# A change to a kernel

A Trainium2 kernel in Tile for eight cores. Each change is traced through the code before it is run; then its result is given, and at the end why.

## The inputs

From the reference program:

~~~python
D_MODEL = 1024
BATCH = 1
SEQ = 512
DEPTH = 1
HEAD_DIM = 64
MIX_WIDTH = D_MODEL
RWKV_WIDTH = MIX_WIDTH // 2
FOX_WIDTH = MIX_WIDTH - RWKV_WIDTH
RWKV_HEADS = RWKV_WIDTH // HEAD_DIM
FOX_HEADS = FOX_WIDTH // HEAD_DIM
DECAY_LORA = 64
AAA_LORA = 64
GATE_LORA = 128
RWKV_IN = 3 * RWKV_WIDTH + DECAY_LORA + AAA_LORA + GATE_LORA
FOX_IN = 3 * FOX_WIDTH + FOX_HEADS
IN_WIDTH = RWKV_IN + FOX_IN
RWKV_SPLITS = [RWKV_WIDTH, 2 * RWKV_WIDTH, 3 * RWKV_WIDTH,
               3 * RWKV_WIDTH + DECAY_LORA, 3 * RWKV_WIDTH + DECAY_LORA + AAA_LORA]
FOX_SPLITS = [FOX_WIDTH, 2 * FOX_WIDTH, 3 * FOX_WIDTH]
Q_BLOCK = 128
N_EXPERTS = 32
TOP_K = 4
D_FF = D_MODEL
MOE_BLOCK = 128
SWIGLU_ALPHA = 1.702
SWIGLU_LIMIT = 7.0
RMS_EPS = 1e-5
RWKV_GN_EPS = 64e-5
kernel_name = "hymba_rwkv7_fox_moe_layer"
~~~

The reference program's inputs, by name, type and shape, before any split over the cores:

~~~text
x: bfloat16 [1, 512, 1024]
attn_norm_g: bfloat16 [1, 1024]
w_in: bfloat16 [1, 1024, 3336]
rwkv_mu: bfloat16 [1, 1792]
rwkv_w0: bfloat16 [1, 512]
rwkv_w_up: bfloat16 [1, 64, 512]
rwkv_a0: bfloat16 [1, 512]
rwkv_a_up: bfloat16 [1, 64, 512]
rwkv_g_up: bfloat16 [1, 128, 512]
rwkv_k_k: bfloat16 [1, 512]
rwkv_k_a: bfloat16 [1, 512]
rwkv_r_k: bfloat16 [1, 8, 64]
rwkv_ln_w: bfloat16 [1, 512]
rwkv_ln_b: bfloat16 [1, 512]
fox_f_bias: bfloat16 [1, 8]
fox_out_g: bfloat16 [1, 512]
w_out: bfloat16 [1, 1024, 1024]
ffn_norm_g: bfloat16 [1, 1024]
router_w: bfloat16 [1, 1024, 32]
router_b: bfloat16 [1, 32]
expert_w1: bfloat16 [1, 32, 1024, 2048]
expert_b1: bfloat16 [1, 32, 2048]
expert_w2: bfloat16 [1, 32, 1024, 1024]
expert_b2: bfloat16 [1, 32, 1024]
final_norm_g: bfloat16 [1024]
~~~

## The kernel

This version passes the check below. Parts that the changes do not touch are left out, as marked.

~~~python
import numpy as np
from concourse import bass, mybir
F32 = mybir.dt.float32
F16 = mybir.dt.float16
BF = mybir.dt.bfloat16
I32 = mybir.dt.int32
AF = mybir.ActivationFunctionType
OP = mybir.AluOpType
AX = mybir.AxisListType
GROUPS = [list(range(8))]
CAP = 96
SCALE_LN = 2.0 ** 30
DEC = float(np.exp(-0.5))
def input_shard_spec():
    m = ("core_a", "core_b", "hbm")
    return {
        "rwkv_w0": (None, m),
        "rwkv_w_up": (None, None, m),
        "rwkv_a0": (None, m),
        "rwkv_a_up": (None, None, m),
        "rwkv_g_up": (None, None, m),
        "rwkv_k_k": (None, m),
# ... lines 23 to 32 left out
def kernel(tc, ins, outs):
    nc = tc.nc
    V, A, G, PE, SP = nc.vector, nc.scalar, nc.gpsimd, nc.tensor, nc.sync
    out = outs[0]
    LO, HI = slice(0, 64), slice(64, 128)
    const = tc.alloc_tile_pool(name="const", bufs=1)
    wp = tc.alloc_tile_pool(name="wp", bufs=8)
    psum = tc.alloc_tile_pool(name="ps", bufs=7, space=bass.MemoryType.PSUM)
    def bank(shape, dt=F32, name="bk"):
        return psum.tile(shape, dt, tag="b", name=name)
    wbank = psum.tile([128, 512], F32, tag="warm", bufs=1, name="wbank")
    def warm(lhsT, rhs, n=1):
        sz = rhs.free_size() if hasattr(rhs, "free_size") else rhs.shape[-1]
        m = lhsT.shape[-1]
        for _ in range(n):
            i = PE.matmul(wbank[0:m, 0:sz], lhsT, rhs, start=True, stop=True)
        return i
    def wslot(shape, dt=BF, name="ws"):
        return wp.tile(shape, dt, tag="w", name=name)
    def ct(shape, dt, name):
        return const.tile(shape, dt, name=name)
    def act(o, i, f, **kw):
        return A.activation(o, i, f, **kw)
# ... lines 56 to 63 left out
    NR = 16
# ... lines 65 to 71 left out
    FX = 1792
# ... lines 73 to 75 left out
    A.dma_start(out=agr[:], in_=ins["attn_norm_g"][0:1, :].rearrange("o (k c) -> (o k) c", c=128))
    SP.dma_start(out=w_sb[:, :, 256:512], in_=wsrc[:, :, 1536:1792])
    mu = ins["rwkv_mu"]
    A.dma_start(out=prow[3:5, :], in_=mu[0:1, 1536:1792].rearrange("o (g c) -> (o g) c", c=128))
# ... lines 80 to 82 left out
    SP.dma_start(out=pr3[0:3, 0, :], in_=mu3[:, bass.ds(pid * 64, 64)])
    SP.dma_start(out=pr3[0:3, 1, :], in_=mu3[:, bass.ds(pid * 64, 64)])
    for dst, base in ((128, 512), (0, 0), (576, 1024), (512, FX), (640, FX + 512), (768, FX + 1024)):
        SP.dma_start(out=w_sb[:, :, dst:dst + 64], in_=wsrc[:, :, bass.ds(pid * 64 + base, 64)])
    with nc.allow_non_contiguous_dma(reason="one gate column"):
        SP.dma_start(out=w_sb[:, :, 832:833], in_=wsrc[:, :, bass.ds(pid + (FX + 1536), 1)])
# ... lines 89 to 111 left out
    eps_rms = ct([128, 1], F32, "eps_rms")
# ... lines 113 to 117 left out
    for _ in range(22):
# ... lines 119 to 124 left out
    pool_a = tc.alloc_tile_pool(name="pa", bufs=1)
    def f32t(name):
        return pool_a.tile([128, 512], F32, tag="F", bufs=11, name=name)
    def h16t(name, dt=F16):
        return pool_a.tile([128, 512], dt, tag="H", bufs=15, name=name)
    def half(name, dt=F16):
        return pool_a.tile([128, 256], dt, tag="Q", bufs=10, name=name)
# ... lines 132 to 136 left out
    for b in range(4):
        lr = pool_a.tile([128, 1], F32, tag="lr", bufs=4, name="lr")
# ... lines 139 to 166 left out
    msk = pool_a.tile([128, 4, 128], BF, name="msk")
# ... lines 168 to 208 left out
    def proj(c):
        p = bank([128, 512], F32, f"pu{c}")
        for k in range(8):
            last_mm[0] = PE.matmul(p[:], w_sb[:, k, c * 128:(c + 1) * 128], hT[:, k, :], start=k == 0, stop=k == 7)
        return p
    def shift(p, mc, name, hs=slice(0, 128)):
        u = f32t(name)
        act(u[hs, :], p[hs, :], AF.Identity, scale=omu[hs, mc:mc + 1])
        V.scalar_tensor_tensor(u[hs, 1:512], p[hs, 0:511], pc[hs, mc:mc + 1], u[hs, 1:512], op0=OP.mult, op1=OP.add)
        return u
    def recip1p(e, o, hs=slice(0, 128)):
        V.tensor_scalar(e[hs, :], e[hs, :], 1.0, 2.0 ** 62, op0=OP.add, op1=OP.min)
        act(e[hs, :], e[hs, :], AF.Ln)
        act(o[hs, :], e[hs, :], AF.Exp, scale=-1.0)
# ... lines 223 to 265 left out
    WC = pool_a.tile([128, 4], F32, name="WC")
# ... lines 267 to 269 left out
    AR = pool_a.tile([128, 4, 2, 128], F32, name="AR")
# ... lines 271 to 273 left out
    KB = f32t("KB")
# ... lines 275 to 277 left out
    KE = f32t("KE")
    V.tensor_mul(KE[:], KB[:], E2[:])
    u_v = shift(p_vq, 2, "u_v", HI)
    qT = pool_a.tile([128, 512], F16, name="qT")
    kT = pool_a.tile([128, 512], F16, name="kT")
# ... lines 283 to 291 left out
    fl = pool_a.tile([128, 4], F32, name="fl")
    V.tensor_scalar(fl[:], pvt[:, :, 64], fb[:], None, op0=OP.add)
    fa = pool_a.tile([128, 4], F32, name="fa")
    act(fa[:], fl[:], AF.Abs)
    act(fa[:], fa[:], AF.Exp, scale=-1.0)
    act(fa[:], fa[:], AF.Ln, bias=1.0)
    lf = pool_a.tile([128, 4], F32, name="lf")
    V.scalar_tensor_tensor(lf[:], fl[:], 0.0, fa[:], op0=OP.min, op1=OP.subtract)
    fv = pool_a.tile([128, 4, 64], F16, name="fv")
    act(fv[:], pvt[:, :, 0:64], AF.Copy)
    p_fk = proj(5)
    act(kT[LO, :], p_fk[LO, :], AF.Copy)
    p_gl = proj(3)
    ptt = bank([1, 4], F32, "ptt")
    PE.matmul(ptt[:], ones32[:, 0:1], lf[:], start=True, stop=True)
    tsc = pool_a.tile([1, 4], F32, name="tsc")
    V.tensor_tensor_scan(tsc[:], ones32[0:1, 0:4], ptt[:], 0.0, op0=OP.mult, op1=OP.add)
    V.tensor_add(lf[0:1, 1:4], lf[0:1, 1:4], tsc[0:1, 0:3])
    for _ in range(3):
        wi = warm(w_sb[:, 0, 384:512], hT[:, 0, :], 1)
        tc.add_manual_dep(wi.ins, last_mm[0].ins.name, mybir.DependencyInfo(mybir.DependencyClass.NoSync, mybir.DependencyReason.DATA) if hasattr(mybir.DependencyClass, "NoSync") else mybir.DependencyInfo(mybir.DependencyClass.Sync, mybir.DependencyReason.DATA), reason="after the projections")
    kbe = h16t("kbe")
    V.tensor_mul(kbe.rearrange("p (c t) -> p c t", c=4), KE.rearrange("p (c t) -> p c t", c=4), WC[:].unsqueeze(2).to_broadcast([128, 4, 128]))
    va = h16t("va")
    act(va[LO, :].rearrange("p (c t) -> p c t", c=4), AR[LO, :, 0, :], AF.Copy)
    act(va[HI, :], u_v[HI, :], AF.Copy)
    rho16 = h16t("rho16")
    G.tensor_copy(rho16[LO, :].rearrange("p (c t) -> p c t", c=4), AR[LO, :, 1, :])
    NT = h16t("NT")
    N_ = h16t("N_")
    EnT = h16t("EnT")
    BT = h16t("BT")
    DT = h16t("DT")
    def as3(t):
        return t.rearrange("p (c t) -> p c t", c=4)
# ... lines 327 to 330 left out
    paes = []
    for hv in range(2):
        pae = bank([128, 2, 2, 128], F32, "pae")
        for j in range(2):
            c = 2 * hv + j
            PE.matmul(pae[:, j].rearrange("p a t -> p (a t)"), KE[HI, c * 128:(c + 1) * 128], AR[HI, c, :, :].rearrange("p a t -> p (a t)"), start=True, stop=True)
        paes.append(pae)
    bd_ev = [None, None]
    def nt_half(hv):
        V.tensor_mul(as3(NT)[:, 2 * hv:2 * hv + 2, :], paes[hv][:, :, 0, :], mAE[:, 0, :].unsqueeze(1).to_broadcast([128, 2, 128]))
    def en_half(hv):
        V.tensor_mul(as3(EnT)[:, 2 * hv:2 * hv + 2, :], paes[hv][:, :, 1, :], mAE[:, 1, :].unsqueeze(1).to_broadcast([128, 2, 128]))
    def bc4(m, n=4):
        return m[:].unsqueeze(1).to_broadcast([128, n, 128])
    tok = pool_a.tile([128, 4, 256], F16, name="tok")
    def tokens(hv):
        pt = bank([128, 2, 256], F32, "pt")
        for j in range(2):
            c = 2 * hv + j
            PE.matmul(pt[:, j, 0:128], va[:, c * 128:(c + 1) * 128], cmat[:], start=True, stop=True)
            PE.matmul(pt[:, j, 128:256], kbe[:, c * 128:(c + 1) * 128], sgn[:], start=True, stop=True)
        return lambda: act(tok[:, 2 * hv:2 * hv + 2, :], pt[:], AF.Copy)
    XB = h16t("XB")
    def pairs_bd(hv):
        pbd = bank([128, 2, 2, 128], F32, "pbd")
        for j in range(2):
            c = 2 * hv + j
            PE.matmul(pbd[:, j].rearrange("p a t -> p (a t)"), KE[LO, c * 128:(c + 1) * 128], AR[LO, c, :, :].rearrange("p a t -> p (a t)"), start=True, stop=True)
        def ev():
            V.tensor_mul(as3(BT)[:, 2 * hv:2 * hv + 2, :], pbd[:, :, 0, :], mBD[:, 0, :].unsqueeze(1).to_broadcast([128, 2, 128]))
            V.tensor_mul(as3(DT)[:, 2 * hv:2 * hv + 2, :], pbd[:, :, 1, :], mBD[:, 1, :].unsqueeze(1).to_broadcast([128, 2, 128]))
        return ev
    def make_xb():
        pBV = bank([128, 4, 64], F32, "pBV")
        for c in range(4):
            PE.matmul(pBV[:, c, :], BT[:, c * 128:(c + 1) * 128], tok[:, c, 64:128], start=True, stop=True)
        def ev():
            V.tensor_copy(as3(XB)[:, :, 64:128], pBV[:])
            G.tensor_copy(as3(XB)[:, :, 0:64], tok[:, :, 0:64])
        return ev
    mix = ct([128, 512], F16, "mix")
    lsum = pool_a.tile([128, 4], F32, name="lsum")
    oss = pool_a.tile([128, 4], F32, name="oss")
    osb = pool_a.tile([128, 4, 64], F32, name="osb")
    Pfs = {}
    def fox_score(j):
        n = 128 * (j + 1)
        pS = bank([128, 512], F32, "pS")
        if j:
            PE.matmul(pS[:, 0:n - 128], qT[:, j * 128:(j + 1) * 128], kT[:, 0:n - 128], start=True, stop=True)
        PE.matmul(pS[:, n - 128:n], qT[:, j * 128:(j + 1) * 128], kT[:, n - 128:n], start=True, stop=False)
        PE.matmul(pS[:, n - 128:n], identb[:], cneg[:], start=False, stop=True)
        def ev():
            nm = pool_a.tile([128, 1], F32, tag="nm", bufs=2, name="nm")
            V.tensor_reduce(nm[:], pS[:, 0:n], axis=AX.X, op=OP.max, negate=True)
            Pf = h16t("Pf")
            act(Pf[:, 0:n], pS[:, 0:n], AF.Exp, bias=nm[:], accum_out=lsum[:, j:j + 1])
            Pfs[j] = Pf
        return ev
    PTs = {}
    def fox_tr(j):
        n = 128 * (j + 1)
        Pf = Pfs[j]
        pPT = bank([128, 512], F16, "pPT")
        for i in range(j + 1):
            PE.transpose(pPT[:, i * 128:(i + 1) * 128], Pf[:, i * 128:(i + 1) * 128], ident16[:])
        def ev():
            PT = h16t("PT")
            V.tensor_copy(PT[:, 0:n], pPT[:, 0:n])
            PTs[j] = PT
        return ev
    def fox_out(j):
        PT = PTs[j]
        po = bank([128, 64], F32, "po")
        for i in range(j + 1):
            PE.matmul(po[:], PT[:, i * 128:(i + 1) * 128], fv[:, i, :], start=i == 0, stop=i == j)
        def ev():
            oj = pool_a.tile([128, 64], BF, tag="oj", bufs=2, name="oj")
            act(oj[:], po[:], AF.Square, accum_out=oss[:, j:j + 1])
            act(osb[:, j, :], po[:], AF.Copy)
        return ev
    def fox_end():
        l2 = pool_a.tile([128, 4], F32, name="l2")
        V.scalar_tensor_tensor(l2[:], lsum[:], 64e-5, lsum[:], op0=OP.mult, op1=OP.mult)
        V.tensor_add(l2[:], l2[:], oss[:])
        act(l2[:], l2[:], AF.Ln, scale=1.0 / 64.0)
        act(l2[:], l2[:], AF.Exp, scale=-0.5)
        o16 = pool_a.tile([128, 4, 64], F16, name="o16")
        V.tensor_mul(o16[:], osb[:], l2[:].unsqueeze(2).to_broadcast([128, 4, 64]))
        st["o16"] = o16
    def fox_end2():
        o16 = st["o16"]
        pOT = bank([64, 512], F16, "pOT")
        for j in range(4):
            PE.transpose(pOT[:, j * 128:(j + 1) * 128], o16[:, j, :], ident16[:])
        V.tensor_scalar(mix[LO, :], pOT[:], pc[LO, 12:13], None, op0=OP.mult)
    st = {}
    def gate1():
        st["ug"] = u_g = shift(p_gl, 4, "u_g")
    def gate1b():
        u_g = st["ug"]
        eg = f32t("eg")
        act(eg[:], u_g[:], AF.Exp, scale=-1.0)
        sg = h16t("sg")
        recip1p(eg, sg)
        st["sg"] = sg
        rkk = h16t("rkk", F16)
        V.scalar_tensor_tensor(rkk[LO, :], u_r[LO, :], pc[LO, 9:10], KB[LO, :], op0=OP.mult, op1=OP.mult)
        st["rkk"] = rkk
    def gate2():
        pg = bank([128, 512], F32, "pg")
        PE.matmul(pg[:], gup[:], st["sg"][:], start=True, stop=True)
        pb = bank([128, 512], F32, "pb")
        PE.matmul(pb[:], ones16[LO, :], st["rkk"][LO, :], start=True, stop=True)
        def ev():
            g1 = f32t("g1")
            g2 = f32t("g2")
            V.tensor_mul(g2[HI, :], u_v[HI, :], pb[HI, :])
            act(g1[HI, :], pg[HI, :], AF.Copy, scale=pc[HI, 10:11])
            V.scalar_tensor_tensor(g2[HI, :], g2[HI, :], pc[HI, 11:12], pg[HI, :], op0=OP.add, op1=OP.mult)
            st["g1"], st["g2"] = g1, g2
        return ev
    gate1()
    for hv in range(2):
        bd_ev[hv] = pairs_bd(hv)
    def hs(h):
        return slice(256 * h, 256 * h + 256)
    def as2(t):
        return t.rearrange("p (c t) -> p c t", c=2)
    nto = {}
    for z in (2, 4, 8, 16, 32, 64):
        nto[z] = pool_a.tile([128, 512], F16, name=f"nto{z}")
    def mk_nto(z, E):
        E.tensor_mul(as3(nto[z]), as3(NT), bc4(off[z]))
# ... lines 465 to 484 left out
    fill = {
        2: [lambda: tokens(0), lambda: tokens(1)],
        4: [lambda: bd_ev[0], lambda: fox_score(0), lambda: fox_score(1)],
        8: [lambda: bd_ev[1], lambda: fox_tr(0), lambda: fox_score(2)],
        16: [lambda: make_xb(), lambda: fox_tr(1), lambda: fox_out(0), lambda: fox_score(3)],
        32: [lambda: fox_tr(2), lambda: fox_out(1), gate2],
        64: [lambda: fox_tr(3), lambda: fox_out(2)],
    }
    for z in (2, 4, 8, 16, 32, 64):
        Xs = []
        for h in range(2):
# ... lines 496 to 498 left out
            X = half("X")
            if h == 0:
                act(X[:], pX[:], AF.Copy)
            else:
                V.tensor_copy(X[:], pX[:])
            Xs.append(X)
        evs = [f() for f in fill[z]]
        for h in range(2):
            X = Xs[h]
            if z < 64:
                pT = bank([128, 256], F32, "pT")
                for j in range(2):
                    cj = slice(j * 128, (j + 1) * 128)
                    PE.matmul(pT[:, cj], ident16[:], Ts[h][:, cj], start=True, stop=False)
                    PE.matmul(pT[:, cj], TTs[h][:, cj], X[:, cj], start=False, stop=True)
                Tn = half("Tn")
                act(Tn[:], pT[:], AF.Copy)
                Ts[h] = Tn
            pTT = bank([128, 256], F32, "pTT")
            for j in range(2):
                cj = slice(j * 128, (j + 1) * 128)
                PE.matmul(pTT[:, cj], X[:, cj], TTs[h][:, cj], start=True, stop=True)
            TTn = half("TTn") if z < 64 else TTfin[:, hs(h)]
            V.tensor_add(TTn[:] if z < 64 else TTn, pTT[:], TTs[h][:])
            TTs[h] = TTn
        for f in evs:
            f()
        if z == 2:
            act(kT[64:65, :], pcum[:], AF.Copy, scale=-1.0)
            V.scalar_tensor_tensor(kT[96:97, :], pcum[:], -1.0, kT[64:65, :], op0=OP.mult, op1=OP.subtract)
    TT = TTfin
    pP = bank([128, 512], F32, "pP")
    Pm = h16t("Pm")
    for h in range(2):
        for j in range(2):
            c = 2 * h + j
            cs = slice(c * 128, (c + 1) * 128)
            PE.matmul(pP[:, cs], TT[:, cs], XB[:, cs], start=True, stop=True)
    act(Pm[:, hs(0)], pP[:, hs(0)], AF.Copy)
    V.tensor_copy(Pm[:, hs(1)], pP[:, hs(1)])
    dW = pool_a.tile([64, 2, 64], F32, name="dW")
    for j in range(2):
        G.tensor_scalar(dW[:, j, :], ident32[LO, LO], WC[LO, j + 1:j + 2], None, op0=OP.mult)
    pG = bank([64, 2, 64], F32, "pG")
    Ms = pool_a.tile([64, 3, 64], F16, name="Ms")
    GT = pool_a.tile([64, 2, 64], F16, name="GT")
    pM = {}
    def m_part(c):
        pM[c] = bank([64, 64], F32, "pM")
        PE.matmul(pM[c][:], tok[:, c, 128:192], tok[:, c, 64:128], start=True, stop=False)
        PE.matmul(pM[c][:], tok[:, c, 192:256], Pm[:, c * 128 + 64:(c + 1) * 128], start=False, stop=c == 0)
    zer = pool_a.tile([128, 64], F16, name="zer")
    V.memset(zer[:], 0.0)
    chain = [None]
    def mm(o, l, r, start, stop):
        i = PE.matmul(o, l, r, start=start, stop=stop)
        if chain[0] is not None:
            tc.add_manual_dep(i.ins, chain[0].ins.name, mybir.DependencyInfo(mybir.DependencyClass.NoSync, mybir.DependencyReason.DATA), reason="order")
        chain[0] = i
    def m_two(c):
        pM[c] = bank([64, 64], F32, "pM")
        mm(pM[c][:], tok[:, c, 128:192], tok[:, c, 64:128], True, False)
        mm(pM[c][:], tok[:, c, 192:256], Pm[:, c * 128 + 64:(c + 1) * 128], False, c == 0)
    pY = bank([128, 512], F32, "pY")
    pRY = bank([128, 512], F32, "pRY")
    def ry(c):
        mm(pRY[:, c * 128:(c + 1) * 128], Pm[:, c * 128:(c + 1) * 128], EnT[:, c * 128:(c + 1) * 128], True, True)
    def de(c):
        cs = slice(c * 128, (c + 1) * 128)
        mm(pY[HI, cs], tok[:, c, 64:128], DT[:, cs], False, False)
        mm(pY[HI, cs], Pm[:, c * 128 + 64:(c + 1) * 128], EnT[:, cs], False, False)
    Rm = h16t("Rm")
    m_two(0)
    act(Ms[:, 0, :], pM[0][:], AF.Copy)
    for j in range(2):
        mm(pG[:, j, :], Pm[:, (j + 1) * 128:(j + 1) * 128 + 64], tok[:, j + 1, 192:256], True, True)
        V.tensor_add(GT[:, j, :], pG[:, j, :], dW[:, j, :]) if False else None
    V.tensor_add(GT[:], pG[:], dW[:])
    m_two(1)
    for c in range(4):
        ry(c)
    mm(pM[1][:], GT[:, 0, :], Ms[:, 0, :], False, True)
    act(Ms[:, 1, :], pM[1][:], AF.Copy)
    for h in (hs(0), hs(1)):
        V.tensor_add(Rm[LO, h], pRY[LO, h], rho16[LO, h])
    m_two(2)
    mm(pY[HI, :], zer[:], EnT[:], True, False)
    mm(pM[2][:], GT[:, 1, :], Ms[:, 1, :], False, True)
    act(Ms[:, 2, :], pM[2][:], AF.Copy)
    for c in range(4):
        de(c)
    for c in range(1, 4):
        mm(pY[HI, c * 128:(c + 1) * 128], Ms[:, c - 1, :], Rm[LO, c * 128:(c + 1) * 128], False, c == 3)
    ysq = h16t("ysq", BF)
    G.memset(ysq[LO, :], 0.0)
    pvar = bank([128, 512], F32, "pvar")
    rs = f32t("rs")
    g1, g2 = st["g1"], st["g2"]
    for c in (1, 3):
        if c % 2 == 1:
            h = hs(c // 2)
            act(ysq[HI, h], pY[HI, h], AF.Square)
            V.tensor_mul(g1[HI, h], g1[HI, h], pY[HI, h])
    fox_out(3)()
    fox_end()
    for h in (hs(0), hs(1)):
        PE.matmul(pvar[:, h], o64b[HI, :], ysq[HI, h], start=True, stop=True)
    fox_end2()
    for h in (hs(0), hs(1)):
        act(rs[HI, h], pvar[HI, h], AF.Ln, bias=eps_gn[HI, :])
    for h in (hs(0), hs(1)):
        act(rs[HI, h], rs[HI, h], AF.Exp, scale=-0.5)
        V.tensor_mul(rs[HI, h], rs[HI, h], g1[HI, h])
        V.tensor_add(mix[HI, h], rs[HI, h], g2[HI, h])
    warm(ident16[:], ysq[:], 6)
    pool_a.release()
    wo_sb = wslot([128, 8, 1024], BF, "wo_sb")
    dmas = []
    gdep = []
    def wdma(o, i):
        d = SP.dma_start(out=o, in_=i)
        if len(dmas) >= 4:
            tc.add_manual_dep(d.ins, dmas[-4].ins.name, mybir.DependencyInfo(mybir.DependencyClass.Sync, mybir.DependencyReason.DATA), reason="pace")
        if gdep:
            tc.add_manual_dep(d.ins, gdep[0].ins.name, mybir.DependencyInfo(mybir.DependencyClass.Sync, mybir.DependencyReason.DATA), reason="after exchange")
        dmas.append(d)
    wosrc = ins["w_out"][0]
    for half, base in ((0, 512), (1, 0)):
        for q in range(2):
            wdma(wo_sb[half * 64:half * 64 + 64, 4 * q:4 * q + 4, :],
                 wosrc[base + q * 256:base + q * 256 + 256, :].rearrange("(c p) d -> p c d", p=64))
    w1s = ins["expert_w1"][0]
    w2s = ins["expert_w2"][0]
    def load_expert(e, dma, part=0):
        s1 = w1s[e].rearrange("(k p) f -> p k f", p=128)
        s2 = w2s[e].rearrange("(k p) f -> p k f", p=128)
        res = []
        for hv in range(2):
            if hv == 0 and part == 2:
                continue
            t = wslot([128, 4, 2048], BF, f"w1_{hv}")
            for k in range(4):
                dma(t[:, k, :], s1[:, 4 * hv + k, :])
            res.append(t)
            if part == 1:
                return res
        t = wslot([128, 8, 1024], BF, "w2")
        for k in range(4):
            dma(t[:, 2 * k:2 * k + 2, :], s2[:, 2 * k:2 * k + 2, :])
        res.append(t)
        return res
    wts = {}
    for e in range(2):
        wts[e] = load_expert(e, wdma)
    rwb = ct([128, 8, 32], BF, "rwb")
    G.dma_start(out=rwb[:], in_=ins["router_w"][0].rearrange("(k p) e -> p k e", p=128))
    rbb = ct([64, 32], BF, "rbb")
    G.dma_start(out=rbb[:], in_=ins["router_b"][0].partition_broadcast(64))
    b1r = ct([32, 256], BF, "b1r")
    G.dma_start(out=b1r[:], in_=ins["expert_b1"][0].rearrange("e (j c) -> (e j) c", c=256))
    rw32 = ct([128, 8, 32], F32, "rw32")
    G.tensor_copy(rw32[:], rwb[:])
    pb1 = bank([128, 2, 32], BF, "pb1")
    b1r3 = b1r.rearrange("r (p t) -> r p t", t=2)
    b1d = ct([32, 2, 128], BF, "b1d")
    for t in range(2):
        G.tensor_copy(b1d[:, t, :], b1r3[:, :, t])
        PE.transpose(pb1[:, t, :], b1d[:, t, :], identb[0:32, 0:32])
    b1c = ct([128, 2, 32], F32, "b1c")
    V.tensor_copy(b1c[:, 0, :], pb1[:, 0, :])
    V.tensor_scalar(b1c[:, 1, :], pb1[:, 1, :], 1.0, None, op0=OP.add)
    iot32 = ct([128, CAP], F32, "iot32")
    G.iota(iot32[:], pattern=[[1, CAP]], base=1, channel_multiplier=0, allow_small_or_imprecise_dtypes=True)
    pm = tc.alloc_tile_pool(name="pm", bufs=1)
    xo = pm.tile([64, 1024], BF, name="xo")
    pidG = G.partition_id()
    G.dma_start(out=xo[:], in_=ins["x"][0, bass.ds(pidG * 64, 64), :])
    gff = pm.tile([64, 1024], BF, name="gff")
    A.dma_start(out=gff[:], in_=ins["ffn_norm_g"][0].partition_broadcast(64))
    gfin = pm.tile([64, 1024], BF, name="gfin")
    A.dma_start(out=gfin[:], in_=ins["final_norm_g"][:].partition_broadcast(64))
    mixA = ct([128, 8, 64], F16, "mixA")
    warm(ident16[:], mix[:, 0:256], 6)
    with tc.collective(replica_groups=GROUPS, shared_outs=[mixA[:]], sems=1) as cc:
        (recv,) = cc.sems
        n = cc.remote_dma_broadcast_einops(mixA[:], mix[:], remote_sem=recv, rearrange="R p (S t) -> S p R t")
        cc.wait_inc(recv, 16, acquire=[mixA[:]])
    warm(ident16[:], mix[:], 1)
    id2 = pm.tile([128, 128], F16, name="id2")
    V.tensor_copy(id2[:], ident16[:])
    sel = pm.tile([128, 4, 64], F16, name="sel")
    V.memset(sel[:], 0.0)
    for b in range(4):
        s4 = id2.rearrange("p (r a) -> p a r", a=16)
        with nc.allow_low_precision("exact 0/1"):
            V.tensor_reduce(sel[:, b, :].rearrange("p (a f) -> p a f", f=4)[:, :, b], s4, axis=AX.X, op=OP.add)
    h2all = pm.tile([128, 4, 1024], F16, name="h2all")
    gall = pm.tile([128, 4, 4], F32, name="gall")
    x2 = pm.tile([64, 1024], F32, name="x2")
    OT = pm.tile([128, 3, 1024], F16, name="OT")
    ROWS = {0: [(0, 96, 0, 0)], 1: [(0, 32, 96, 0), (32, 64, 0, 1)],
# ... lines 700 to 703 left out
    xg = pm.tile([64, 1024], F32, tag="big", bufs=1, name="xg")
    for h in range(2):
        hs = slice(h * 512, (h + 1) * 512)
        for c in range(8):
            pxm = PE.matmul(px[h][:], mixA[:, c, :], wo_sb[:, c, hs], start=c == 0, stop=c == 7)
            pxf = pxf or pxm
        V.tensor_add(x2[:, hs], px[h][:], xo[:, hs])
        sj = pm.tile([64, 512], BF, tag="sj", bufs=1, name="sj")
        act(sj[:], x2[:, hs], AF.Square, accum_out=s2[:, h:h + 1])
        V.tensor_mul(xg[:, hs], x2[:, hs], gff[:, hs])
    gdep.append(pxf)
    wts[2] = load_expert(2, wdma, part=1)
    gdep.clear()
    r2 = ct([64, 1], F32, "r2")
    V.tensor_add(r2[:], s2[:, 0:1], s2[:, 1:2])
    act(r2[:], r2[:], AF.Ln, scale=1.0 / 1024.0, bias=eps_rms[LO, :])
    act(r2[:], r2[:], AF.Exp, scale=-0.5)
    b2r = pm.tile([32, 1024], BF, name="b2r")
    G.dma_start(out=b2r[:], in_=ins["expert_b2"][0])
    h2 = pm.tile([64, 1024], F16, name="h2")
    V.tensor_scalar(h2[:, 0:512], xg[:, 0:512], r2[:], None, op0=OP.mult)
    act(h2[:, 512:1024], xg[:, 512:1024], AF.Copy, scale=r2[:])
    with tc.collective(replica_groups=GROUPS, shared_outs=[h2all[:], gall[:]], sems=2) as cc:
        r_h, r_g = cc.sems
        cc.remote_dma_broadcast_einops(h2all[:], h2[:], remote_sem=r_h, repeat="R (a b) d -> S (R a) b d", sizes={"a": 16})
        xgT = pm.tile([128, 8, 64], F32, name="xgT")
        pxT = bank([128, 8, 64], F32, "pxT")
        for k in range(8):
            PE.transpose(pxT[:, k, :], xg[:, k * 128:(k + 1) * 128], ident32[LO, LO])
        V.tensor_copy(xgT[:], pxT[:])
        pl = bank([64, 32], F32, "pl")
        for k in range(8):
            PE.matmul(pl[:], xgT[:, k, :], rw32[:, k, :], start=k == 0, stop=k == 7)
        lg = pm.tile([64, 32], F32, name="lg")
        V.scalar_tensor_tensor(lg[:], pl[:], r2[:], rbb[:], op0=OP.mult, op1=OP.add)
        m8 = pm.tile([64, 8], F32, name="m8")
        V.max(m8[:], lg[:])
        nm1 = pm.tile([64, 1], F32, name="nm1")
        V.tensor_scalar(nm1[:], m8[:, 0:1], -1.0, None, op0=OP.mult)
        eg2 = pm.tile([64, 32], F32, name="eg2")
        act(eg2[:], lg[:], AF.Exp, bias=nm1[:])
        gm = pm.tile([64, 32], F32, name="gm")
        gs = pm.tile([64, 1], F32, name="gs")
        V.scalar_tensor_tensor(gm[:], lg[:], m8[:, 3:4], eg2[:], op0=OP.is_ge, op1=OP.mult, accum_out=gs[:])
        V.reciprocal(gs[:], gs[:])
        V.tensor_scalar(gm[:], gm[:], gs[:], None, op0=OP.mult)
        cc.remote_dma_broadcast_einops(gall[:], gm[:], remote_sem=r_g, rearrange="R (a b) (S e) -> S (R a) b e", sizes={"a": 16, "e": 4})
        cc.wait_inc(r_g, 16, acquire=[gall[:]])
        cc.wait_inc(r_h, 16, acquire=[h2all[:]])
    def add_b2():
        gm16 = pm.tile([64, 32], F16, name="gm16")
        G.tensor_copy(gm16[:], gm[:])
        pgm = bank([32, 64], F16, "pgm")
        PE.transpose(pgm[:], gm16[:], ident16[LO, LO])
        gmT = pm.tile([32, 64], F16, name="gmT")
        act(gmT[:], pgm[:], AF.Copy)
        for h in range(2):
            hs = slice(h * 512, (h + 1) * 512)
            pb2 = bank([64, 512], F32, "pb2")
            PE.matmul(pb2[:], gmT[:], b2r[:, hs], start=True, stop=True)
            V.tensor_add(x2[:, hs], x2[:, hs], pb2[:])
    g16 = pm.tile([128, 4, 4], F16, name="g16")
    g16c = V.tensor_copy(g16[:], gall[:])
    mk = pm.tile([128, 4, 4], BF, name="mk")
    V.tensor_scalar(mk[:], gall[:], 0.0, None, op0=OP.is_gt)
    prk = bank([128, 4, 4], F32, "prk")
    for b in range(4):
        for b2 in range(b + 1):
            lmm = PE.matmul(prk[:, b, :], ltb[:] if b2 == b else onesb[:], mk[:, b2, :], start=b2 == 0, stop=b2 == b)
    rk = pm.tile([128, 4, 4], F32, name="rk")
    V.scalar_tensor_tensor(rk[:], prk[:], 1.0, mk[:], op0=OP.add, op1=OP.mult)
    for q in range(2):
        wi = warm(ident16[:], h2all[:, 1 + q, 0:512], 1)
        tc.add_manual_dep(wi.ins, lmm.ins.name, mybir.DependencyInfo(mybir.DependencyClass.NoSync, mybir.DependencyReason.DATA), reason="after the ranks")
    Pall = pm.tile([128, 4, 384], F16, name="Pall")
    Pg = pm.tile([128, 4, 384], F16, name="Pg")
    def build_P(e):
        es = slice(CAP * e, CAP * e + CAP)
        V.tensor_tensor(Pall[:, :, es], iot32[:].unsqueeze(1).to_broadcast([128, 4, CAP]),
                        rk[:, :, e].unsqueeze(2).to_broadcast([128, 4, CAP]), op=OP.is_equal)
        return Pall[:, :, es]
    def build_Pg(e):
        es = slice(CAP * e, CAP * e + CAP)
        G.tensor_tensor(Pg[:, :, es], Pall[:, :, es], g16[:, :, e].unsqueeze(2).to_broadcast([128, 4, CAP]), op=OP.mult)
    def gather(P):
        XgT = pm.tile([128, 8, CAP], F16, tag="XgT", bufs=2, name="XgT")
        for hv in range(2):
            p = bank([128, 4, CAP], F32, "pgx")
            for k4 in range(4):
                k = hv * 4 + k4
                for b in range(4):
                    PE.matmul(p[:, k4, :], h2all[:, b, k * 128:(k + 1) * 128], P[:, b, 0:CAP], start=b == 0, stop=b == 3)
            act(XgT[:, hv * 4:hv * 4 + 4, :], p[:], AF.Copy)
        return XgT
    PgT = pm.tile([128, 3, 512], F16, name="PgT")
    def transp_P(i):
        p = bank([128, 512], F16, "ppt")
        for b in range(4):
            PE.transpose(p[:, b * 128:(b + 1) * 128], Pg[:, b, 128 * i:128 * i + 128], ident16[:])
        act(PgT[:, i, :], p[:], AF.Copy)
    def ffn1(e, XgT, w):
        aT = pm.tile([128, 8, 128], F16, tag=f"aT{e % 2}", bufs=1, name="aT")
        for lo, hi in ((0, 0), (64, 96), (32, 64), (0, 32))[e:e + 1]:
            if hi > lo:
                G.memset(aT[:, :, lo:hi], 0.0)
        for hv in range(2):
            glu = pm.tile([128, 4, CAP], F32, tag="glu", bufs=1, name="glu")
            lin = pm.tile([128, 4, CAP], F32, tag="lin", bufs=1, name="lin")
            sig = pm.tile([128, 4, CAP], F32, tag="sig", bufs=1, name="sig")
            for i in range(2):
                p = bank([128, 4, CAP], F32, "ph")
                for q in range(2):
                    j = hv * 4 + i * 2 + q
                    for t in range(2):
                        for k in range(8):
                            PE.matmul(p[:, 2 * t + q, :], w[k // 4][:, k % 4, j * 256 + t:(j + 1) * 256:2], XgT[:, k, :], start=k == 0, stop=k == 7)
                for q in range(2):
                    j = hv * 4 + i * 2 + q
                    V.tensor_scalar(glu[:, 2 * i + q, :], p[:, q, :], b1c[:, 0, e * 8 + j:e * 8 + j + 1], 7.0, op0=OP.add, op1=OP.min)
                    V.tensor_scalar(lin[:, 2 * i + q, :], p[:, 2 + q, :], b1c[:, 1, e * 8 + j:e * 8 + j + 1], -6.0, op0=OP.add, op1=OP.max)
            act(sig[:], glu[:], AF.Exp, scale=-1.702)
            V.scalar_tensor_tensor(lin[:], lin[:], 8.0, glu[:], op0=OP.min, op1=OP.mult)
            V.tensor_scalar(sig[:], sig[:], 1.0, 2.0 ** 62, op0=OP.add, op1=OP.min)
            act(sig[:], sig[:], AF.Ln)
            act(sig[:], sig[:], AF.Exp, scale=-1.0)
            for s0, n, r0, _ in (ROWS[e] if e in (1, 2) else [(0, CAP, 0 if e == 0 else 32, 0)]):
                V.tensor_mul(aT[:, hv * 4:hv * 4 + 4, r0:r0 + n], lin[:, :, s0:s0 + n], sig[:, :, s0:s0 + n])
        return aT
    def ffn2(e, aT, w2):
        m = CAP if e == 0 else 128
        for h in range(2):
            hs = slice(h * 512, (h + 1) * 512)
            p = bank([128, 512], F32, "po2")
            for j in range(8):
                PE.matmul(p[0:m, :], aT[:, j, 0:m], w2[:, j, hs], start=j == 0, stop=j == 7)
            for q, (s0, n, r0, ti) in enumerate(ROWS[e]):
                if q == 0:
                    act(OT[r0:r0 + n, ti, hs], p[r0:r0 + n, :], AF.Copy)
                else:
                    V.tensor_copy(OT[r0:r0 + n, ti, hs], p[r0:r0 + n, :])
    gdep.append(g16c)
    wts[2] += load_expert(2, wdma, part=2)
    wts[3] = load_expert(3, wdma)
    gdep.clear()
    Ps = [build_P(e) for e in range(4)]
    for e in range(4):
        build_Pg(e)
    Xg, aTs = {}, {}
    Xg[0] = gather(Ps[0])
    aTs[0] = ffn1(0, Xg[0], wts[0])
    add_b2()
    pcn = bank([128, 4], F32, "pcn")
    for b in range(4):
        PE.matmul(pcn[:], onesb[:], mk[:, b, :], start=b == 0, stop=b == 3)
    cmax = pm.tile([128, 1], F32, name="cmax")
    V.tensor_reduce(cmax[:], pcn[:], axis=AX.X, op=OP.max)
    npf = pm.tile([128, 1], F32, name="npf")
    thr = pm.tile([128, 5], F32, name="thr")
    for i in range(5):
        G.memset(thr[:, i:i + 1], float(CAP * (i + 1)))
    cmp5 = pm.tile([128, 5], F32, name="cmp5")
    V.tensor_scalar(cmp5[:], thr[:], cmax[:], None, op0=OP.is_lt)
    V.tensor_reduce(npf[:], cmp5[:], axis=AX.X, op=OP.add)
    npi = pm.tile([128, 1], I32, name="npi")
    V.tensor_copy(npi[:], npf[:])
    for e in range(4):
        if e < 3:
            Xg[e + 1] = gather(Ps[e + 1])
            transp_P(e)
            aTs[e + 1] = ffn1(e + 1, Xg[e + 1], wts[e + 1])
        ffn2(e, aTs[e], wts[e][2])
    y16 = wslot([128, 4, 1024], F16, "y16")
    for h in range(2):
        for b in range(4):
            p = bank([128, 512], F32, "py")
            for i in range(3):
                PE.matmul(p[:], PgT[:, i, b * 128:(b + 1) * 128], OT[:, i, h * 512:(h + 1) * 512], start=i == 0, stop=i == 2)
            o = y16[:, b, h * 512:(h + 1) * 512]
            if b % 2 == 0:
                act(o, p[:], AF.Copy)
            else:
                V.tensor_copy(o, p[:])
    nrep = nc.values_load(npi[0:1, 0:1], min_val=0, max_val=5)
    with tc.If(nrep > 0, preferred_fallthrough_block=False):
        with tc.For_i(0, nrep, 1):
            V.tensor_scalar(rk[:], rk[:], float(-CAP), None, op0=OP.add)
            for e in range(4):
                w = load_expert(e, lambda o, i: SP.dma_start(out=o, in_=i))
                X = gather(build_P(e))
                build_Pg(e)
                a_ = ffn1(e, X, w)
                ffn2(e, a_, w[2])
            for i in range(3):
                transp_P(i)
            for b in range(4):
                for h in range(2):
                    p = bank([128, 512], F32, "py")
                    for i in range(3):
                        PE.matmul(p[:], PgT[:, i, b * 128:(b + 1) * 128], OT[:, i, h * 512:(h + 1) * 512], start=i == 0, stop=i == 2)
                    o = y16[:, b, h * 512:(h + 1) * 512]
                    V.tensor_add(o, o, p[:])
    z = wslot([128, 4, 1024], F16, "z")
    oall = wslot([128, 4, 1024], BF, "oall")
    s3 = ct([64, 2], F32, "s3")
    x3 = pm.tile([64, 1024], F32, tag="big", bufs=1, name="x3")
    x3g = pm.tile([64, 1024], F32, tag="big2", bufs=1, name="x3g")
    with tc.collective(replica_groups=GROUPS, shared_outs=[z[:]], sems=2) as cc:
        rz = cc.sems
        for h in range(2):
            hs = slice(h * 512, (h + 1) * 512)
            cc.remote_dma_broadcast_einops(z[:, :, hs], y16[:, :, hs], remote_sem=rz[h], rearrange="R (S a) b d -> S (R a) b d")
        for h in range(2):
            hs = slice(h * 512, (h + 1) * 512)
            cc.wait_inc(rz[h], 16, acquire=[z[:, :, hs]])
            p = bank([64, 512], F32, "pz")
            for b in range(4):
                PE.matmul(p[:], sel[:, b, :], z[:, b, hs], start=b == 0, stop=b == 3)
            V.tensor_add(x3[:, hs], p[:], x2[:, hs])
            sj = pm.tile([64, 512], BF, tag="sj", bufs=1, name="sj")
            act(sj[:], x3[:, hs], AF.Square, accum_out=s3[:, h:h + 1])
            V.tensor_mul(x3g[:, hs], x3[:, hs], gfin[:, hs])
    r3 = ct([64, 1], F32, "r3")
    V.tensor_add(r3[:], s3[:, 0:1], s3[:, 1:2])
    act(r3[:], r3[:], AF.Ln, scale=1.0 / 1024.0, bias=eps_rms[LO, :])
    act(r3[:], r3[:], AF.Exp, scale=-0.5)
    ob = pm.tile([64, 1024], BF, name="ob")
    V.tensor_scalar(ob[:, 0:512], x3g[:, 0:512], r3[:], None, op0=OP.mult)
    act(ob[:, 512:1024], x3g[:, 512:1024], AF.Copy, scale=r3[:])
    od = out[0].rearrange("(p b) d -> p b d", b=4)
    with tc.collective(replica_groups=GROUPS, shared_outs=[oall[:]], sems=2) as cc:
        ro = cc.sems
        for h in range(2):
            hs = slice(h * 512, (h + 1) * 512)
            cc.remote_dma_broadcast_einops(oall[:, :, hs], ob[:, hs], remote_sem=ro[h], repeat="R (a b) d -> S (R a) b d", sizes={"a": 16})
        for h in range(2):
            hs = slice(h * 512, (h + 1) * 512)
            cc.wait_inc(ro[h], 16, acquire=[oall[:, :, hs]])
            (SP if h == 0 else A).dma_start(out=od[:, :, hs], in_=oall[:, :, hs])
    pm.release()
    psum.release()
    wp.release()
    const.release()
~~~

## The check

Each version is built for the chip and then run in the instruction-level simulator with its race detector on. The run must end, and the outputs must be finite and agree with the reference within bounds. A version can fail by a data race, a semaphore race, a deadlock, NaN or inf, wrong values, a read of memory that it has not written, or a refusal by the build. The simulator fills memory that was never written with NaN and refuses most reads of bytes that still belong to an earlier tile. Tile gives a tile its slot at its first write; tiles of one tag take their slots in the order in which the code first writes them, while other ready work may be reordered; a deadlock over slots is found when the kernel is built. The race detector takes semaphore waits and drains, with what follows from them, as order. Queue order serves between TensorE's matmuls and transposes, except in the row-tile case below; on another engine it does not order a compute instruction's write after an earlier compute instruction's read, whatever the distance. It also counts as data races, when nothing orders them, two engines on one PSUM bank and 32-partition quadrant, reads included; two matmuls from different row tiles of one tiling mode into one bank and quadrant; and two Pool instructions in which different Q7 cores both read or both write the same 16 partitions, the cores being counted from each operand's start partition. A wait on an engine's compute instruction covers its earlier compute instructions. Most reads of SBUF or PSUM bytes last written under another tensor's name are refused, padding included.

## Change 1, to the kernel above

~~~diff
--- before.py
+++ after.py
@@ -829,9 +829,9 @@
             for s0, n, r0, _ in (ROWS[e] if e in (1, 2) else [(0, CAP, 0 if e == 0 else 32, 0)]):
                 V.tensor_mul(aT[:, hv * 4:hv * 4 + 4, r0:r0 + n], lin[:, :, s0:s0 + n], sig[:, :, s0:s0 + n])
         return aT
-    def ffn2(e, aT, w2):
+    def ffn2(e, aT, w2, halves=(0, 1)):
         m = CAP if e == 0 else 128
-        for h in range(2):
+        for h in halves:
             hs = slice(h * 512, (h + 1) * 512)
             p = bank([128, 512], F32, "po2")
             for j in range(8):
@@ -841,6 +841,20 @@
                     act(OT[r0:r0 + n, ti, hs], p[r0:r0 + n, :], AF.Copy)
                 else:
                     V.tensor_copy(OT[r0:r0 + n, ti, hs], p[r0:r0 + n, :])
+    def combine(y, h, add=False):
+        hs = slice(h * 512, (h + 1) * 512)
+        ps = [bank([128, 512], F32, "py") for _ in range(4)]
+        for b in range(4):
+            for i in range(2):
+                PE.matmul(ps[b][:], PgT[:, i, b * 128:(b + 1) * 128], OT[:, i, hs], start=i == 0, stop=False)
+        for b in range(4):
+            PE.matmul(ps[b][:], PgT[:, 2, b * 128:(b + 1) * 128], OT[:, 2, hs], start=False, stop=True)
+            if add:
+                V.tensor_add(y[:, b, hs], y[:, b, hs], ps[b][:])
+            elif b % 2 == 0:
+                act(y[:, b, hs], ps[b][:], AF.Copy)
+            else:
+                V.tensor_copy(y[:, b, hs], ps[b][:])
     gdep.append(g16c)
     wts[2] += load_expert(2, wdma, part=2)
     wts[3] = load_expert(3, wdma)
@@ -864,27 +878,67 @@
     cmp5 = pm.tile([128, 5], F32, name="cmp5")
     V.tensor_scalar(cmp5[:], thr[:], cmax[:], None, op0=OP.is_lt)
     V.tensor_reduce(npf[:], cmp5[:], axis=AX.X, op=OP.add)
+    npall = pm.tile([128, 8, 1], F32, name="npall")
+    with tc.collective(replica_groups=GROUPS, shared_outs=[npall[:]], sems=1) as cc:
+        (rn,) = cc.sems
+        cc.remote_dma_broadcast_einops(npall[:], npf[:], remote_sem=rn, repeat="R p f -> S p R f")
+        cc.wait_inc(rn, 16, acquire=[npall[:]])
     npi = pm.tile([128, 1], I32, name="npi")
-    V.tensor_copy(npi[:], npf[:])
     for e in range(4):
         if e < 3:
             Xg[e + 1] = gather(Ps[e + 1])
             transp_P(e)
             aTs[e + 1] = ffn1(e + 1, Xg[e + 1], wts[e + 1])
-        ffn2(e, aTs[e], wts[e][2])
+        if e < 3:
+            ffn2(e, aTs[e], wts[e][2])
     y16 = wslot([128, 4, 1024], F16, "y16")
+    z = wslot([128, 4, 1024], F16, "z")
+    oall = wslot([128, 4, 1024], BF, "oall")
+    s3 = ct([64, 2], F32, "s3")
+    r3 = ct([64, 1], F32, "r3")
+    x3 = pm.tile([64, 1024], F32, tag="big", bufs=1, name="x3")
+    x3g = pm.tile([64, 1024], F32, tag="big2", bufs=1, name="x3g")
+    ob = pm.tile([64, 1024], BF, name="ob")
+    od = out[0].rearrange("(p b) d -> p b d", b=4)
+    def finish(acc, x3):
+        with tc.collective(replica_groups=GROUPS, shared_outs=[z[:]], sems=2) as cc:
+            rz = cc.sems
+            for h in range(2):
+                hs = slice(h * 512, (h + 1) * 512)
+                cc.remote_dma_broadcast_einops(z[:, :, hs], y16[:, :, hs], remote_sem=rz[h], rearrange="R (S a) b d -> S (R a) b d")
+            for h in range(2):
+                hs = slice(h * 512, (h + 1) * 512)
+                cc.wait_inc(rz[h], 16, acquire=[z[:, :, hs]])
+                p = bank([64, 512], F32, "pz")
+                for b in range(4):
+                    PE.matmul(p[:], sel[:, b, :], z[:, b, hs], start=b == 0, stop=b == 3)
+                V.tensor_add(x3[:, hs], p[:], acc[:, hs])
+                sj = pm.tile([64, 512], BF, tag="sj", bufs=1, name="sj")
+                act(sj[:], x3[:, hs], AF.Square, accum_out=s3[:, h:h + 1])
+                V.tensor_mul(x3g[:, hs], x3[:, hs], gfin[:, hs])
+        V.tensor_add(r3[:], s3[:, 0:1], s3[:, 1:2])
+        act(r3[:], r3[:], AF.Ln, scale=1.0 / 1024.0, bias=eps_rms[LO, :])
+        act(r3[:], r3[:], AF.Exp, scale=-0.5)
+        V.tensor_scalar(ob[:, 0:512], x3g[:, 0:512], r3[:], None, op0=OP.mult)
+        act(ob[:, 512:1024], x3g[:, 512:1024], AF.Copy, scale=r3[:])
+        with tc.collective(replica_groups=GROUPS, shared_outs=[oall[:]], sems=2) as cc:
+            ro = cc.sems
+            for h in range(2):
+                hs = slice(h * 512, (h + 1) * 512)
+                cc.remote_dma_broadcast_einops(oall[:, :, hs], ob[:, hs], remote_sem=ro[h], repeat="R (a b) d -> S (R a) b d", sizes={"a": 16})
+            for h in range(2):
+                hs = slice(h * 512, (h + 1) * 512)
+                cc.wait_inc(ro[h], 16, acquire=[oall[:, :, hs]])
+                (SP if h == 0 else A).dma_start(out=od[:, :, hs], in_=oall[:, :, hs])
     for h in range(2):
-        for b in range(4):
-            p = bank([128, 512], F32, "py")
-            for i in range(3):
-                PE.matmul(p[:], PgT[:, i, b * 128:(b + 1) * 128], OT[:, i, h * 512:(h + 1) * 512], start=i == 0, stop=i == 2)
-            o = y16[:, b, h * 512:(h + 1) * 512]
-            if b % 2 == 0:
-                act(o, p[:], AF.Copy)
-            else:
-                V.tensor_copy(o, p[:])
+        ffn2(3, aTs[3], wts[3][2], halves=(h,))
+        combine(y16, h)
+    V.tensor_reduce(npf[:], npall.rearrange("p r f -> p (r f)"), axis=AX.X, op=OP.max)
+    V.tensor_copy(npi[:], npf[:])
+    finish(x2, x3)
     nrep = nc.values_load(npi[0:1, 0:1], min_val=0, max_val=5)
     with tc.If(nrep > 0, preferred_fallthrough_block=False):
+        V.memset(y16[:], 0.0)
         with tc.For_i(0, nrep, 1):
             V.tensor_scalar(rk[:], rk[:], float(-CAP), None, op0=OP.add)
             for e in range(4):
@@ -895,50 +949,9 @@
                 ffn2(e, a_, w[2])
             for i in range(3):
                 transp_P(i)
-            for b in range(4):
-                for h in range(2):
-                    p = bank([128, 512], F32, "py")
-                    for i in range(3):
-                        PE.matmul(p[:], PgT[:, i, b * 128:(b + 1) * 128], OT[:, i, h * 512:(h + 1) * 512], start=i == 0, stop=i == 2)
-                    o = y16[:, b, h * 512:(h + 1) * 512]
-                    V.tensor_add(o, o, p[:])
-    z = wslot([128, 4, 1024], F16, "z")
-    oall = wslot([128, 4, 1024], BF, "oall")
-    s3 = ct([64, 2], F32, "s3")
-    x3 = pm.tile([64, 1024], F32, tag="big", bufs=1, name="x3")
-    x3g = pm.tile([64, 1024], F32, tag="big2", bufs=1, name="x3g")
-    with tc.collective(replica_groups=GROUPS, shared_outs=[z[:]], sems=2) as cc:
-        rz = cc.sems
-        for h in range(2):
-            hs = slice(h * 512, (h + 1) * 512)
-            cc.remote_dma_broadcast_einops(z[:, :, hs], y16[:, :, hs], remote_sem=rz[h], rearrange="R (S a) b d -> S (R a) b d")
-        for h in range(2):
-            hs = slice(h * 512, (h + 1) * 512)
-            cc.wait_inc(rz[h], 16, acquire=[z[:, :, hs]])
-            p = bank([64, 512], F32, "pz")
-            for b in range(4):
-                PE.matmul(p[:], sel[:, b, :], z[:, b, hs], start=b == 0, stop=b == 3)
-            V.tensor_add(x3[:, hs], p[:], x2[:, hs])
-            sj = pm.tile([64, 512], BF, tag="sj", bufs=1, name="sj")
-            act(sj[:], x3[:, hs], AF.Square, accum_out=s3[:, h:h + 1])
-            V.tensor_mul(x3g[:, hs], x3[:, hs], gfin[:, hs])
-    r3 = ct([64, 1], F32, "r3")
-    V.tensor_add(r3[:], s3[:, 0:1], s3[:, 1:2])
-    act(r3[:], r3[:], AF.Ln, scale=1.0 / 1024.0, bias=eps_rms[LO, :])
-    act(r3[:], r3[:], AF.Exp, scale=-0.5)
-    ob = pm.tile([64, 1024], BF, name="ob")
-    V.tensor_scalar(ob[:, 0:512], x3g[:, 0:512], r3[:], None, op0=OP.mult)
-    act(ob[:, 512:1024], x3g[:, 512:1024], AF.Copy, scale=r3[:])
-    od = out[0].rearrange("(p b) d -> p b d", b=4)
-    with tc.collective(replica_groups=GROUPS, shared_outs=[oall[:]], sems=2) as cc:
-        ro = cc.sems
-        for h in range(2):
-            hs = slice(h * 512, (h + 1) * 512)
-            cc.remote_dma_broadcast_einops(oall[:, :, hs], ob[:, hs], remote_sem=ro[h], repeat="R (a b) d -> S (R a) b d", sizes={"a": 16})
-        for h in range(2):
-            hs = slice(h * 512, (h + 1) * 512)
-            cc.wait_inc(ro[h], 16, acquire=[oall[:, :, hs]])
-            (SP if h == 0 else A).dma_start(out=od[:, :, hs], in_=oall[:, :, hs])
+            for h in range(2):
+                combine(y16, h, add=True)
+        finish(x3, x2)
     pm.release()
     psum.release()
     wp.release()
~~~

### Trace

1. Hunks in diff order.
 - `ffn2` gains `halves`; tag "b" PSUM, `OT` columns.
 - New `combine(y, h, add)`: four "py" banks, reads `PgT` and `OT`, writes `y`.
 - New `npall` [128, 8, 1] F32 in pm, plus a one-semaphore collective that broadcasts `npf`.
 - `ffn2(3)` leaves the expert loop.
 - `z` and `oall` (tag "w") are requested earlier; `s3, r3, x3, x3g, ob, od` move up.
 - The tail becomes `finish(acc, x3)`, with two collectives.
 - Main path: `ffn2(3)` by halves, `combine`, max over `npall` into `npf`, copy to `npi`, `finish(x2, x3)`.
 - If block: memset of `y16`, the old loop with `combine(add=True)`, then `finish(x3, x2)`.

2. `ffn2(3, ..., halves=(h,))`. For h=0 the columns are 0:512, for h=1 they are 512:1024. Both calls read `aTs[3]` and `wts[3][2]`, and no later `ffn1` runs on the main path, so nothing overwrites tag `aT1` between them. The other callers use the default (0, 1), so the work is unchanged.

3. Does `combine` read an unwritten part of `OT`? Its first pass reads i=0 and 1, which are global rows 0 to 255. Experts 0 to 2 hold rows 0 to 287 at CAP=96, and their `ffn2` calls cover both halves. Lines of `ROWS` are left out, but the printed entries (`0: (0, 96, 0, 0)`, `1: (0, 32, 96, 0), (32, 64, 0, 1)`) follow that packing. The i=2 matmul comes after `ffn2(3)` for the same half. `PgT[:, 2]` is written by `transp_P(2)` at e=2, and all four `build_Pg` calls come earlier.

4. Banks and accumulation. `ps` makes four tiles, first written in order b=0, 1, 2, 3, i=0 each with `start=True`. Four of seven slots are held, with no further allocation until the evacuations, so all can be released. Each tile is F32 [128, 512], one full 2 KiB bank. Four groups are open at once; the Trainium skill's PSUM page says a first matmul's clearing covers its own bank and written quadrants, so a start in bank b=1 leaves b=0's bits alone. The last matmul accumulates with `start=False`. Each evacuation reads one PSUM tensor; the add form's second input is SBUF `y`, which is legal for VectorE.

5. Weight slots. "w" has eight slots of 16 KiB. From `wo_sb` on, the order is 1 + 3 + 3 + 1 = 8 tiles, then five more for experts 2 and 3, then `y16`, `z`, `oall`. Expert 2's second w1 takes what `wo_sb` or an older tile frees; `y16`, `z` and `oall` need expert 1 or early expert 2 tiles, all finished by `ffn2(2)`. `z` is first written in `finish`, which the code places after expert 3's matmuls. No cycle.

6. Slots inside the loop. Now `y16`, `z` and `oall` all live across it, because `finish(x3, x2)` uses them again. Five slots remain. First trip: e=0 takes three; e=1 takes two and its w2 waits for `w1_0` of e=0, released after `ffn1(0)`. `ffn1(0)` needs nothing of e=1. A middle expert, e=2, repeats this: its tiles need slots from e=0's w2 and e=1's w1. The last, e=3, waits on e=2's w1 at most. Five slots suffice since one expert needs three. Later trips begin after the back-edge barrier.

7. Does every core take the same branch? The new `finish` holds collectives inside `tc.If(nrep > 0)`, so a disagreement would hang. `npf` counts thresholds passed by a core's own four experts and may differ. The broadcast `"R p f -> S p R f"` places each core R's value in `npall[:, R, 0]` on every core: shapes 128, 8, 1 agree. `V.tensor_reduce(npf[:], npall.rearrange(...), op=OP.max)` gives one maximum everywhere, copied to I32 `npi` before `nc.values_load`. All eight cores get the same trip count.

8. Who writes `npall` and `npi` before they are read? Remote writes fill all eight columns, `cc.wait_inc(rn, 16, acquire=[npall[:]])` precedes the reduce, and the old `npi` copy is replaced by one after it. The second write of `npf` follows a DMA read of it; that DMA is an access of the tile in Tile's history, so the write is held. The transfer moves 4-byte runs: slow but not forbidden by the Trainium skill.

9. A core with fewer overflows now runs extra trips. Its `rk` falls by 96 per trip; `iot32` runs 1 to 96. With no rank left in range `Pall` is all zero, so `Pg` and `PgT` are zero. `OT` stays finite from biases and zero gathers, and `combine` adds 0. Values hold.

10. The arithmetic of two finishes. The first computes x3 = combine + x2, `x2` already including `add_b2`. In the If, `V.memset(y16[:], 0.0)` clears the sent part, the loop adds only overflow, and `finish(x3, x2)` forms x2 = overflow + x3. Normalisation is redone from `s3`, and `od` is overwritten. No double counting.

11. Is `z` or `oall` overwritten remotely while still read? Each collective names `shared_outs`, and peers wait for the ready signal. A core's signal for the second `z` has to follow its `pz` matmuls; the one for `oall` has to follow both output DMAs' reads. `y16` memset and the second `ob` write follow earlier sends by tile tracking.

12. The two writes of `od`. Step 11's wait on the first output DMAs is a DMA completion wait, and the Trainium skill's DMA page says only the full increment means that data has landed. Ready signals, remote sends (a core sends to itself too) and `wait_inc` then carry that order to the second pair, on SP and on ACT. So the output is not raced.

13. Space and remaining reuse. Growth is `npall`, 32 bytes per partition, in a build near 200 KiB. A rough sum: wp 128 KiB; pm about 63 KiB; const partly unseen, so the total cannot be formed. `x3` keeps tag "big" after `xg`'s last read, `x3g` keeps "big2", and two more `sj` tiles rotate through one slot by release. `hs` is a local in both new functions, so the outer name does no harm.

14. Weighing. No printed line shows a fault on any schedule. The riskiest access is the second exchange through `z` and `oall` under the If; it closes on `shared_outs=[z[:]]`, `shared_outs=[oall[:]]` and the common `nrep` from the max over `npall`. What remains open is whether the builder accepts a collective in a conditional block and the 4-byte broadcast. A pass is the forecast, a builder refusal or a semaphore complaint next.

Verdict before the run: it passes the check (chance of passing: 69 in 100).

### Result

The version deadlocked.

~~~text
concourse.bass_interp.DeadlockException: Deadlock detected!
Tile w1_0_2299 (needed by I-2286, BassTileLoopBlock from kernel.py::942) is waiting for a slot of tag 'w' of pool 'wp' (bufs=8); only 3 of that tag's slots are held (by oall_2163, y16_2161, z_2162), but this control-flow block can't start until as many are free as its body uses.
If the tiles on a line above must be live at the same time, raise bufs= for their tag or give some of them another tag.
Core 0, ins I-3336, InstRemoteDMABroadcastHostgenTriggerAnt from kernel.py::908 deadlocked waiting for instruction I-3309, InstTensorTensor from kernel.py::853 to complete in instruction I-3336
Core 0, ins I-3336, InstRemoteDMABroadcastHostgenTriggerAnt from kernel.py::908 deadlocked waiting for instruction I-3311, InstTensorTensor from kernel.py::853 to complete in instruction I-3336
Core 0, ins I-3337, InstRemoteDMABroadcastHostgenTriggerAnt from kernel.py::908 deadlocked waiting
~~~

## Why change 1 failed

Another version passed the same check. Against the failing version:

~~~diff
--- before.py
+++ after.py
@@ -629,20 +629,20 @@
                  wosrc[base + q * 256:base + q * 256 + 256, :].rearrange("(c p) d -> p c d", p=64))
     w1s = ins["expert_w1"][0]
     w2s = ins["expert_w2"][0]
-    def load_expert(e, dma, part=0):
+    def load_expert(e, dma, part=0, into=None):
         s1 = w1s[e].rearrange("(k p) f -> p k f", p=128)
         s2 = w2s[e].rearrange("(k p) f -> p k f", p=128)
         res = []
         for hv in range(2):
             if hv == 0 and part == 2:
                 continue
-            t = wslot([128, 4, 2048], BF, f"w1_{hv}")
+            t = into[hv] if into else wslot([128, 4, 2048], BF, f"w1_{hv}")
             for k in range(4):
                 dma(t[:, k, :], s1[:, 4 * hv + k, :])
             res.append(t)
             if part == 1:
                 return res
-        t = wslot([128, 8, 1024], BF, "w2")
+        t = into[2] if into else wslot([128, 8, 1024], BF, "w2")
         for k in range(4):
             dma(t[:, 2 * k:2 * k + 2, :], s2[:, 2 * k:2 * k + 2, :])
         res.append(t)
@@ -900,7 +900,7 @@
     x3g = pm.tile([64, 1024], F32, tag="big2", bufs=1, name="x3g")
     ob = pm.tile([64, 1024], BF, name="ob")
     od = out[0].rearrange("(p b) d -> p b d", b=4)
-    def finish(acc, x3):
+    def finish(y16, acc, x3):
         with tc.collective(replica_groups=GROUPS, shared_outs=[z[:]], sems=2) as cc:
             rz = cc.sems
             for h in range(2):
@@ -935,14 +935,16 @@
         combine(y16, h)
     V.tensor_reduce(npf[:], npall.rearrange("p r f -> p (r f)"), axis=AX.X, op=OP.max)
     V.tensor_copy(npi[:], npf[:])
-    finish(x2, x3)
+    finish(y16, x2, x3)
     nrep = nc.values_load(npi[0:1, 0:1], min_val=0, max_val=5)
     with tc.If(nrep > 0, preferred_fallthrough_block=False):
-        V.memset(y16[:], 0.0)
+        yx = oall.bitcast(F16)
+        V.memset(yx[:], 0.0)
+        wr = [wslot([128, 4, 2048], BF, f"wr{i}") for i in range(2)] + [wslot([128, 8, 1024], BF, "wr2")]
         with tc.For_i(0, nrep, 1):
             V.tensor_scalar(rk[:], rk[:], float(-CAP), None, op0=OP.add)
             for e in range(4):
-                w = load_expert(e, lambda o, i: SP.dma_start(out=o, in_=i))
+                w = load_expert(e, lambda o, i: SP.dma_start(out=o, in_=i), into=wr)
                 X = gather(build_P(e))
                 build_Pg(e)
                 a_ = ffn1(e, X, w)
@@ -950,8 +952,8 @@
             for i in range(3):
                 transp_P(i)
             for h in range(2):
-                combine(y16, h, add=True)
-        finish(x3, x2)
+                combine(yx, h, add=True)
+        finish(yx, x3, x2)
     pm.release()
     psum.release()
     wp.release()
~~~

The message names the fault: the loop block needs slots of tag 'w' that `oall`, `y16` and `z` hold. The change moves `z = wslot(...)` and `oall = wslot(...)` ahead of the loop. `finish(x2, x3)` writes both there, and `finish(x3, x2)` uses the same tiles after it, so neither can be released in between. `combine(y16, h, add=True)` and the second send keep `y16` as well. Of `bufs=8`, five slots stay free.

The body calls `load_expert(e, ...)` for four experts, three tiles each: twelve requests. By the message, this block cannot start until enough slots are free for its body. How many it needs is not printed, but it exceeds five. The later lines, a send waiting for `V.tensor_add` in `combine`, are likely consequences: the second `finish` waits for a loop that never starts.

In the passing kernel the same twelve requests stood beside `y16` alone; `z` and `oall` were first written after the loop.

The repair cures it. `into=wr` makes all four experts reuse three tiles, so the body's demand is three. `yx = oall.bitcast(F16)` and `finish(yx, x3, x2)` let `y16` end with the first `finish(y16, x2, x3)`, leaving only `z` and `oall` carried across.

On a chip. The build stops while the instructions are being ordered, so no program exists and nothing reaches a chip.

The trace in hindsight. Step 6 went wrong. It correctly found `y16`, `z` and `oall` live across the loop and five slots left, then closed with "Five slots suffice since one expert needs three." That traces slots being recycled from expert to expert once the body runs. It assumed, without checking, that the loop may start with fewer slots than its body uses. The message's rule sets the demand at the block's entry. The printed code gave the warning: twelve `wslot` requests per trip in `for e in range(4)`, against `bufs=8` less three held, where the passing kernel carried one held tile.

"Later trips begin after the back-edge barrier" is true but does not help, since the first trip never starts. Step 5's "No cycle" covers only the straight-line part before the loop, and nothing in the result contradicts it there. Step 14's "No printed line shows a fault on any schedule" is therefore false as well. It ranked the exchange as the riskiest access and left the slot count out of the weighing. Its two named doubts, a collective inside the `If` and the 4-byte broadcast, both stand in the passing version too.

To carry over. When a change keeps more tiles of a tag live across a Tile loop whose body requests tiles of that tag, count the slots left at the block's entry, where the whole body sets the demand, not only what one iteration step needs at a time.
